# Transformer layer: attention and convolution branches, gated mix, gated feed-forward, norms

A Trainium2 kernel in Tile, and a series of changes to it. Each change is traced through the code, then its result is given.

The kernel computes one layer for 256 rows of width 1024. `x` for the first products and the weight matrices arrive from `wpack` in chunks of up to 2048 columns, held in `raw` tiles with four slots plus four early homes. ScalarE and VectorE split each operand into an F32R high part and a low remainder, and TensorE forms most products from three matmuls (high by high, high by low, low by high) that accumulate in PSUM. Four `acc` banks and four banks of `QK` fill PSUM at the start, and transposes run as 16-bit DMA transposes of half-words. The reads and writes recorded for each tile give the waits between engines and DMAs, and a slot passes to a new tile after the old tile's last access.

## The inputs

The reference program's inputs, by name, type and shape:

~~~text
x: float32 [1, 256, 1024]
positions: int32 [1, 256]
w_in: float32 [1, 1024, 5120]
b_gate: float32 [1, 2048]
w_attn_out: float32 [1, 512, 1024]
conv_w_mix: float32 [1, 3, 512]
w_conv_out: float32 [1, 512, 1024]
w_o: float32 [1, 1024, 1024]
ln1_g: float32 [1, 1024]
ln1_b: float32 [1, 1024]
w_up: float32 [1, 1024, 5632]
conv_w_ffn: float32 [1, 3, 5632]
w_down: float32 [1, 2816, 1024]
ln2_g: float32 [1, 1024]
ln2_b: float32 [1, 1024]
~~~

## The kernel

This version passes the check below. Parts that the changes do not touch are left out, as marked.

~~~python
import math
from contextlib import ExitStack
import concourse.bass as bass
import concourse.tile as tile
from concourse import mybir
from concourse._compat import with_exitstack
F32 = mybir.dt.float32
F32R = mybir.dt.float32r
BF16 = mybir.dt.bfloat16
I32 = mybir.dt.int32
U16 = mybir.dt.uint16
AF = mybir.ActivationFunctionType
ALU = mybir.AluOpType
P = 128
S = 256
D = 1024
KT = D // P
H = 8
HD = 64
AW = 512
CW = 512
DFF = 2816
NP = DFF // P
ALPHA = 2.0 ** 0.25
EPS = 1e-5
SCALE = 1.0 / math.sqrt(HD)
NEG = -1e30
INV_FREQ = [1.0, 0.1939227432012558, 0.03760603070259094, 0.007292664609849453,
            0.0014142135623842478, 0.00027424818836152554, 5.318295734468848e-05,
            1.0313385246263351e-05]
TWO_PI = 6.283185307179586
PI_LO = 3.1415925
MAGIC = 12582912.0
def two_pi_parts(n, bits):
    parts, rest = [], TWO_PI
    for _ in range(n):
        e = math.floor(math.log2(rest))
        q = 2.0 ** (e - bits + 1)
        c = math.floor(rest / q) * q
        parts.append(c)
        rest -= c
    parts.append(rest)
    return parts
CHUNK = 2048
PIECES = {0: (0, 256, 768, 1280, 1792), 1: (0, 768, 1792), **{c: (0, 1024, 2048) for c in range(36, 41)}}
OFF_B, OFF_C, OFF_H, OFF_G = 3 * AW, 3 * AW + CW, 3 * AW + 2 * CW, 3 * AW + 3 * CW
TAIL = 8
LAST = 4
DOWNS = {3: 2, 4: 1, 5: 2, 6: 2, 7: 1, 8: 2, 9: 2, 10: 2}
def ffn_order():
    out, d = [], 0
    for c in range(NP // 2):
        out.extend(("up", c, v) for v in range(4))
        for _ in range(DOWNS.get(c, 0)):
            out.append(("dn", d, 0))
            d += 1
    out.extend(("dn", i, 0) for i in range(d, NP))
    assert d == NP - TAIL
    return out
def plan():
    chunks, units, first = [], [], {}
    def chunk(*us):
        c, off = len(chunks), 0
        chunks.append([])
        for k, n, blocks in us:
            chunks[c].append(len(units))
            units.append((c, off, k, n, blocks))
            off += k * n
        assert off <= CHUNK
    def mark(name):
        first[name] = len(units)
    def rows(w, k):
        chunk(*[(1, D, [(w, k + u, k + u + 1, 0, D)]) for u in range(2)])
# ... lines 74 to 78 left out
    for off in (OFF_H, OFF_C, OFF_B):
        mark(off)
        for half in range(2):
            chunk(*[(2, 512, [("w_in", k, k + 1, off, off + 512) for k in (4 * half + 2 * u, 4 * half + 2 * u + 1)])
                    for u in range(2)])
    for nb in range(4):
        mark(("g", nb))
        for half in range(2):
            chunk(*[(2, 512, [("w_in", k, k + 1, OFF_G + nb * 512, OFF_G + nb * 512 + 512)
                              for k in (4 * half + 2 * u, 4 * half + 2 * u + 1)]) for u in range(2)])
    for nh in range(2):
        for nm in ("co", "ao"):
# ... lines 91 to 93 left out
    for k in range(0, 8, 2):
        rows("w_o", k)
    order = ffn_order()
    for o in range(0, len(order), 2):
        us = []
        for e, (kind, c, v) in enumerate(order[o:o + 2]):
            if kind == "up":
                first.setdefault(("up", c), len(units) + e)
                us.append((2, 512, [("w_up", k, k + 1, a + (2 * c + i) * P, a + (2 * c + i + 1) * P)
                                    for k in (2 * v, 2 * v + 1) for i in range(2) for a in (0, DFF)]))
            else:
                first["dn", c] = len(units) + e
                us.append((1, D, [("w_dn", c, c + 1, 0, D)]))
        chunk(*us)
    return chunks, units, first
def transfers(chunks, units):
    out, at = [], 0
    for c, us in enumerate(chunks):
        end = units[us[-1]][1] + units[us[-1]][2] * units[us[-1]][3]
        cuts = PIECES.get(c, (0, end))
        assert cuts[-1] == end
        out.append([])
# ... lines 116 to 120 left out
def layer_kernel(ctx: ExitStack, tc: tile.TileContext, x, wpack, cpack, b_gate, ln1_g, ln1_b, ln2_g, ln2_b, out):
    nc = tc.nc
    cst = ctx.enter_context(tc.tile_pool(name="cst", bufs=1))
    big = ctx.enter_context(tc.tile_pool(name="big", bufs=1))
    wp = ctx.enter_context(tc.tile_pool(name="wp", bufs=1))
    tmp = ctx.enter_context(tc.tile_pool(name="tmp", bufs=1))
    psum = ctx.enter_context(tc.tile_pool(name="psum", bufs=4, space=bass.MemoryType.PSUM))
    single = ExitStack()
    ps_pool = single.enter_context(tc.tile_pool(name="qk", bufs=2, space=bass.MemoryType.PSUM))
    ctx.enter_context(tc.manual_schedule())
    def acc_bank(name):
        return psum.tile([P, 512], F32, tag="acc", name=name)
    def ps_bank(name):
        return ps_pool.tile([P, 512], F32, tag="ps", name=name)
    def scratch(shape, name, bufs=None, tag="scr"):
        return tmp.tile(shape, F32, tag=tag, name=name, bufs=bufs or 5)
    halves = None
    xr = None
    RAW_BUFS, HL_BUFS = 4, 11
    RAW_HOMES = {4: "d8", 5: "e8", 6: "rows", 7: "x"}
    EARLY = RAW_BUFS + len(RAW_HOMES)
    chunks, plan_units, U = plan()
    blocks = transfers(chunks, plan_units)
    units = [dict(chunk=c, off=off, shape=(k, n), h=None, l=None) for c, off, k, n, _ in plan_units]
    raws = []
    hold = []
    def issue_dma(c):
        c = min([c] + hold)
        while len(raws) <= c and len(raws) < len(chunks):
            i = len(raws)
            if i in RAW_HOMES:
                t = big.tile([P, CHUNK], F32, tag=RAW_HOMES[i], name=f"raw{i}")
            else:
                t = wp.tile([P, CHUNK], F32, tag="raw", name=f"raw{i}", bufs=RAW_BUFS)
            raws.append(t)
            for j, (a, b, off) in enumerate(blocks[i]):
                queue = nc.scalar if i == 0 and j % 2 else nc.sync
                queue.dma_start(t[:, a:b], wpack[off:off + P * (b - a)].rearrange("(p n) -> p n", p=P))
    def issue_ready():
        while len(raws) < len(chunks) and all(units[u]["l"] is not None for u in chunks[len(raws) - RAW_BUFS]):
            n = len(raws)
            issue_dma(n)
            if len(raws) == n:
                return
    def load_xr():
        nonlocal xr
        xr = big.tile([P, 2, D], F32, tag="x", name="xr")
        nc.sync.dma_start(xr, x[0].rearrange("(t p) d -> p t d", p=P))
    LAST_UNITS = [U["dn", i] for i in range(NP - LAST, NP)]
    negmean = cst.tile([P, LAST], F32, name="negmean")
    def alloc(u, part, tag):
        k, n = units[u]["shape"]
        units[u][part] = wp.tile([P, k, n], F32R, tag=tag, name=f"{tag}{u}", bufs=HL_BUFS)
    def split_start(u):
        issue_dma(units[u]["chunk"] + RAW_BUFS - 1)
        alloc(u, "h", "wh")
        alloc(u, "l", "wl")
        return units[u]["h"], units[u]["l"]
# ... lines 179 to 188 left out
    MEAN_AHEAD = 3
    def row_mean(u):
        j = LAST_UNITS.index(u)
        raw = raw_of(u)[:, 0]
        nc.scalar.activation(raw, raw, AF.Copy, accum_out=negmean[:, j:j + 1])
        nc.gpsimd.tensor_scalar(negmean[:, j:j + 1], negmean[:, j:j + 1], -1.0 / D, None, op0=ALU.mult)
    def split_l(u):
        alloc(u, "l", "wl")
# ... lines 197 to 202 left out
    def raw_of(u):
        un = units[u]
        k, n = un["shape"]
        return raws[un["chunk"]][:, un["off"]:un["off"] + k * n].rearrange("p (k n) -> p k n", k=k)
    def split_part(u, k0, k1, eng=None):
        un = units[u]
        hl_split(un["h"][:, k0:k1], un["l"][:, k0:k1], raw_of(u)[:, k0:k1], eng)
    def split(u, eng=None):
        if u < len(units) and units[u]["h"] is None:
            split_start(u)
            split_part(u, 0, units[u]["shape"][0], eng)
        elif u < len(units) and units[u]["l"] is None:
            split_l(u)
    def low(l, src, h):
        nc.vector.tensor_tensor(l, src, h.bitcast(F32), op=ALU.subtract)
    def hl_split(h, l, src, eng=None):
        nc.scalar.activation(h, src, AF.Copy)
        (eng or nc.vector).tensor_tensor(l, src, h.bitcast(F32), op=ALU.subtract)
    issue_dma(1)
    warm = acc_bank("warm")
    def warm_up(n):
        some = nc.const_aps.tensor(1.0, (P, P), BF16)
        for i in range(n):
            nc.tensor.matmul(warm[:, 0:P], some, some, start=True, stop=True)
    warm_up(31)
    mask = scratch([P, 512], "mask", tag="fc", bufs=2)
    for c in range(3):
        nc.gpsimd.memset(mask[:, c * P:(c + 1) * P], 0.0)
    nc.gpsimd.affine_select(out=mask[:, 256:384], in_=mask[:, 256:384], compare_op=ALU.is_ge, fill=NEG, base=0,
                            pattern=[[-1, P]], channel_multiplier=1)
    nc.gpsimd.affine_select(out=mask[:, 0:128], in_=mask[:, 0:128], compare_op=ALU.is_ge, fill=NEG, base=0,
                            pattern=[[-1, P]], channel_multiplier=1)
    MASK = [mask[:, 0:128], mask[:, 128:384]]
    PCOL = [slice(0, 128), slice(128, 384)]
    neghalf = cst.tile([P, 1], F32, name="neghalf")
    nc.gpsimd.memset(neghalf, -0.5)
    neghalf2 = cst.tile([P, 1], F32, name="neghalf2")
    invf = cst.tile([P, 8], F32, name="invf")
    for i, f in enumerate(INV_FREQ):
        nc.gpsimd.memset(invf[:, i:i + 1], f)
    consts = cst.tile([P, 146 + 2 * KT], F32, name="consts")
    nc.sync.dma_start(consts, cpack)
    posi = consts[:, 144:146].bitcast(I32)
    LN1G, LN1B = (consts[:, 146 + i * KT:146 + (i + 1) * KT] for i in range(2))
    xT = big.tile([P, KT, 2, S], F32R, tag="xT", name="xT")
    xh, xl = xT[:, :, 0], xT[:, :, 1]
    def w_ffn(tap, j):
        return consts[:, tap * 44 + j:tap * 44 + j + 1]
    def w_mix(tap, j):
        return consts[:, 132 + tap * 4 + j:133 + tap * 4 + j]
    cs = cst.tile([P, 2, 2, 8], F32, name="cs")
    RT = {}
# ... lines 255 to 279 left out
    def mm3(o, ah, al, bh, bl, start, stop):
        nc.tensor.matmul(o, ah, bh, start=start, stop=False)
        nc.tensor.matmul(o, ah, bl, start=False, stop=False)
        nc.tensor.matmul(o, al, bh, start=False, stop=stop)
    def unit_rows(u, k0, banks, ah, al, first, last, ts=(0, 1)):
        un = units[u]
        nk = un["shape"][0]
        for t in ts:
            for k in range(nk):
                mm3(banks[t], ah[:, k0 + k, t * P:(t + 1) * P], al[:, k0 + k, t * P:(t + 1) * P],
                    un["h"][:, k, :], un["l"][:, k, :], first and k == 0, last and k == nk - 1)
    LA = 4
    MIXW = (0, 0, 0, 0)
    MIXS = (10, 10, 8, 11)
    YH = (5, 6, 7, 8, 8, 9, 10, 10, 11, 11, 12, 13, 13, 14, 14, 15, 16, 17, 17, 18, 18, 18, 18, 18)
    YL = (4, 5, 6, 7, 8, 8, 9, 10, 10, 11, 11, 11, 12, 13, 13, 14, 14, 16, 17, 17, 18, 18, 18, 18)
    QK = [ps_pool.tile([P, 2, AW], F32, tag="qk", name=f"qk{t}") for t in range(2)]
    qkH = qkHT = None
    qkT = big.tile([P, 2, 2, KT, P], F32R, tag="b16", name="qkT")
    vpt = big.tile([P, 3584], F32R, tag="c16", name="vpt")
    vp = vpt[:, 0:2048].rearrange("p (t g n) -> p t g n", t=2, g=4)
    PT = vpt[:, 2048:3584].rearrange("p (a j n) -> p a j n", a=2, j=2)
    aT = yT = None
    def qk_plain(t, m):
        nonlocal qkH
        if qkH is None:
            qkH = big.tile([P, 2, 2, 2 * AW], U16, tag="rows", name="qkH")
# ... lines 307 to 321 left out
    def qk_transpose(t):
        nonlocal qkHT
        if qkHT is None:
            qkHT = big.tile([P, 2, 16, P], U16, tag="x", name="qkHT")
        nc.sync.dma_start_transpose(qkHT[:, t], qkH[:, t].rearrange("p w n -> p (w n)"))
    QW = {}
# ... lines 328 to 335 left out
    def qk_part(a, e, t):
        return qkT[:, a, t].rearrange("p (m g) q -> p m (g q)", m=2)[:, :, e * 256:(e + 1) * 256]
    def qk_h(e, t):
        nc.scalar.activation(qk_part(0, e, t), QW[e, t], AF.Copy)
    def qk_l(e, t):
        low(qk_part(1, e, t), QW[e, t], qk_part(0, e, t))
    SB, SM, PR = {}, {}, {}
    def scores(ps):
        for p in ps:
            SB[p] = [ps_bank(f"s{p}_{j}") for j in range(2)]
        for p in ps:
            for t in (1, 0):
                for a, b in ((0, 0), (0, 1), (1, 0))[::2 - t]:
                    for j in range(2):
                        hs = slice(j * HD, (j + 1) * HD)
                        o = SB[p][j][:, t * 256:t * 256 + 256].rearrange("p (a n) -> p a n", a=2)
                        k = qkT[hs, b, :, 4 + p] if t == 1 else qkT[hs, :, 0, 4 + p]
                        if t == 0 and a == 1:
                            o, k = o[:, 0], qkT[hs, 0, 0, 4 + p]
                        nc.tensor.matmul(o, qkT[hs, a, t, p], k, start=a == b, stop=a == 1)
    def masked(p):
        st = tmp.tile([P, 16], F32, tag="st", name=f"st{p}", bufs=4)
        if p == 2:
            SM["late"] = big.tile([P, 2, 2, 384], F32, tag="rows", name="sm23")
# ... lines 360 to 386 left out
    def words(p):
        return PR[p][0].rearrange("p j n -> p (j n)").bitcast(U16).rearrange("p (n h) -> p h n", h=2)
    def probs_halves(p):
        nonlocal halves
        if p == 0:
            halves = big.tile([P, 2, 1536], U16, tag="x", name="halves")
        nc.vector.tensor_copy(halves[:, 0].rearrange("p (h n) -> p h n", h=2), words(p))
    def probs_T(p):
        nc.sync.dma_start_transpose(halves[:, 1].rearrange("p (m q) -> p m q", q=P), halves[:, 0])
    def probs_words(p):
        src = halves[:, 1].rearrange("p (h n) -> p h n", h=2)
        if STEPS["wE"][p]:
            nc.vector.tensor_copy(words(p), src)
        else:
            nc.scalar.activation(words(p).rearrange("p h n -> p n h"), src.rearrange("p h n -> p n h"), AF.Copy)
    def probs_h(p):
        nc.scalar.activation(PT[:, 0], PR[p][0], AF.Copy)
    def probs_l(p):
        low(PT[:, 1], PR[p][0], PT[:, 0])
    def attend(p):
        o = PR[p, "o"] = [ps_bank(f"av{p}_{j}").rearrange("p (a s) -> p a s", a=2) for j in range(2)]
        for j in range(2):
            js = slice(j * P, (j + 1) * P)
            nc.tensor.matmul(o[j], vp[:, 0, p, js], PT[:, :, j, 0:256], start=True, stop=False)
            nc.tensor.matmul(o[j][:, :, P:S], vp[:, 1, p, js], PT[:, :, j, 256:384], start=False, stop=True)
    def attend_out(p):
        PR[p, "c"] = [scratch([P, 2, S], f"ac{p}_{j}") for j in range(2)]
        for j in range(2):
            nc.scalar.activation(PR[p, "c"][j][0:HD], PR[p, "o"][j][HD:P], AF.Copy)
    def attend_sum(p):
        c, o = PR[p, "c"], PR[p, "o"]
        for j in range(2):
            nc.vector.tensor_tensor(c[0][j * HD:(j + 1) * HD], o[j][0:HD], c[j][0:HD], op=ALU.add)
        nc.vector.tensor_tensor(c[0][:, 0], c[0][:, 0], c[0][:, 1], op=ALU.add)
    def attend_h(p):
        nonlocal aT
        if aT is None:
            aT = big.tile([P, 4, 2, S], F32R, tag="d8", name="aT")
        nc.scalar.activation(aT[:, p, 0, :], PR[p, "c"][0][:, 0], AF.Copy)
    def attend_l(p):
        low(aT[:, p, 1, :], PR[p, "c"][0][:, 0], aT[:, p, 0, :])
    beside = {}
    def at(u, part, f, *a):
        beside.setdefault(u, {}).setdefault(part, []).append((f, a))
    def at_once(u, part, f, *a):
        beside.setdefault(u, {}).setdefault(part, []).insert(0, (f, a))
    done = {"h": 0, "l": 0}
    SPLIT_LAST = U[("up", 0)] + 2
    def slot(u, products=None):
# ... lines 436 to 438 left out
        for f, a in mine.get("pe", []) + mine.get("act", []):
            f(*a)
        ahead = AHEAD[u - C0] if 0 <= u - C0 < len(AHEAD) else (LA + 1, LA)
        while done["h"] <= min(u + ahead[0], SPLIT_LAST):
            if units[done["h"]]["h"] is None:
# ... lines 444 to 453 left out
    def v_parts(t):
        o = vp[:, t].rearrange("p g (a d) -> p g a d", d=HD)
        return o[:, :, 0:4:2], o[:, :, 1:4:2], banks[2][t].rearrange("p (g j d) -> p g j d", g=4, j=2)
    def evac_v():
        for t in range(2):
            h, _, b = v_parts(t)
            nc.scalar.activation(h, b, AF.Copy)
    def v_low(t):
        h, l, b = v_parts(t)
        low(l, b, h)
    def open_ps():
        nonlocal ps_pool
        single.close()
        ps_pool = single.enter_context(tc.tile_pool(name="ps", bufs=4, space=bass.MemoryType.PSUM))
    C0 = U[OFF_H]
    EARLY_SPLITS = C0 + 6
    STEPS = dict(vl=[3, 0],
# ... lines 471 to 504 left out
    AHEAD = list(zip(STEPS["lah"], STEPS["lal"]))
    def on(engine, step, f, *a):
        u, part = divmod(step, 2)
        at(C0 + u, (("act", "act2"), ("first", "dve"))[engine][part], f, *a)
# ... lines 509 to 534 left out
    def x_split(k):
        issue_dma(max(k + RAW_BUFS - 1, min(k, RAW_BUFS) + EARLY - 1))
        if k == 1:
            nc.vector.tensor_copy(xh[:, k, :], raws[k][:, 0:S])
            low(xl[:, k, :], raws[k][:, 0:S], xh[:, k, :])
        else:
            hl_split(xh[:, k, :], xl[:, k, :], raws[k][:, 0:S])
    def qkv_split(k):
        if k < KT:
            x_split(k)
            u = U["qkv"] + 3 * k + 1
            if k < 3:
                split_start(u)
                split_part(u, 0, 1)
                split_part(u, 1, 2)
            split(u)
            split(u + 1)
    def qkv_weights(k, m):
        ua, ub = (units[U["qkv"] + 3 * k + 1 + e] for e in range(2))
        return (ub["h"][:, 0, :], ub["l"][:, 0, :]) if m == 2 else (ua["h"][:, m, :], ua["l"][:, m, :])
    banks = [[QK[t][:, m] for t in range(2)] for m in range(2)] + [[acc_bank(f"v{t}") for t in range(2)]]
    def qkv_passes(k, m, ts, ps):
        wh, wl = qkv_weights(k, m)
        for t in ts:
            for p in ps:
                nc.tensor.matmul(banks[m][t], (xl if p == 2 else xh)[:, k, t * P:(t + 1) * P], wl if p == 1 else wh,
                                 start=k == 0 and p == 0, stop=k == KT - 1 and p == 2)
    def low_last(k, m):
        for p in (0, 2, 1):
            qkv_passes(k, m, (0, 1), (p,))
    w0, wh0, wl0 = (a[:, 0] for a in (raw_of(1), *split_start(1)))
    def first_q(c, ps, n=256):
        cc = slice(c * 256, c * 256 + n)
        for p in ps:
            for t in range(2):
                nc.tensor.matmul(banks[0][t][:, cc], (xl if p == 2 else xh)[:, 0, t * P:(t + 1) * P],
                                 (wl0 if p == 1 else wh0)[:, cc], start=c == 0 and p == 0, stop=False)
    issue_dma(EARLY - 1)
    nc.scalar.activation(xh[:, 0, 0:P], raws[0][:, 0:P], AF.Copy)
    nc.vector.tensor_copy(xh[:, 0, P:S], raws[0][:, P:S])
    nc.vector.tensor_copy(wh0[:, 0:256], w0[:, 0:256])
    nc.vector.tensor_tensor(xl[:, 0, :], raws[0][:, 0:S], xh[:, 0, :].bitcast(F32), op=ALU.subtract)
    first_q(0, (0,))
    nc.scalar.activation(wh0[:, 256:512], w0[:, 256:512], AF.Copy)
    first_q(1, (0,))
    first_q(0, (2,), 512)
    for c in range(2):
        cc = slice(c * 256, c * 256 + 256)
        low(wl0[:, cc], w0[:, cc], wh0[:, cc])
        first_q(c, (1,))
    w1, h1, l1 = (a[:, 1] for a in (raw_of(1), units[1]["h"], units[1]["l"]))
    nc.scalar.activation(h1[:, 0:256], w1[:, 0:256], AF.Copy)
    nc.vector.tensor_copy(h1[:, 256:512], w1[:, 256:512])
    low(l1, w1, h1)
    low_last(0, 1)
    w2, h2, l2 = (a[:, 0] for a in (raw_of(2), *split_start(2)))
    nc.scalar.activation(h2[:, 0:256], w2[:, 0:256], AF.Copy)
    nc.vector.tensor_copy(h2[:, 256:512], w2[:, 256:512])
    low(l2, w2, h2)
    low_last(0, 2)
    qkv_split(1)
    qkv_split(2)
    for k in range(1, KT):
        for m in range(3):
            if KT - 3 <= k < KT - 1 and m < 2:
                split(C0 + 2 * (k - KT + 3) + m)
            if k == 1:
                low_last(k, m)
            elif k < KT - 1:
                qkv_passes(k, m, (0, 1), (0, 1, 2))
            elif m < 2:
                if m == 0:
                    for u in range(C0 + 4, EARLY_SPLITS):
                        split(u)
# ... lines 609 to 618 left out
    CB = {}
    z16 = big.tile([P, 4096], U16, tag="e8", name="z16")
    b16 = big.tile([P, 4096], U16, tag="d8", name="b16")
    def planes(a):
        return a.rearrange("p (w n) -> p w n", w=2)
    def h_copy(t):
        CB["z", t] = scratch([P, 512], f"cz{t}")
        nc.scalar.activation(CB["z", t], CB["h"][t], AF.Copy)
    def z_mul(t):
        nc.vector.tensor_tensor(CB["z", t], CB["c"][t], CB["z", t], op=ALU.mult)
    def z_halves(t):
        dst, src = planes(z16[:, t * 1024:(t + 1) * 1024]), CB["z", t].bitcast(U16).rearrange("p (n w) -> p w n", w=2)
        if STEPS["zhE"][t]:
            nc.vector.tensor_copy(dst, src)
        else:
            nc.scalar.activation(dst, src, AF.Copy)
    def turn(t, a):
        nc.sync.dma_start_transpose(a[:, 2048:].rearrange("p (m t q) -> p m t q", t=2, q=P)[:, :, t], a[:, t * 1024:(t + 1) * 1024])
    def turned(a, pr):
        return planes(a[:, 2048:])[:, :, pr * 512:(pr + 1) * 512].rearrange("p w (e s) -> p w e s", e=2)
    def join(eng, dst, src):
        if eng:
            nc.vector.tensor_copy(dst, src)
        else:
            nc.scalar.activation(dst.rearrange("p w e s -> p e s w"), src.rearrange("p w e s -> p e s w"), AF.Copy)
    def conv1(pr):
        z = CB["z", "T", pr] = scratch([P, 2, S + 2], f"z{pr}", tag="z", bufs=1)
        nc.vector.memset(z[:, :, 0:2], 0.0)
        dst = z.rearrange("p e s -> p (e s)").bitcast(U16).rearrange("p (e s w) -> p w e s", e=2, w=2)[:, :, :, 2:S + 2]
        join(STEPS["c1E"][pr], dst, turned(z16, pr))
    def b_halves(t):
        nc.scalar.activation(planes(b16[:, t * 1024:(t + 1) * 1024]), CB["b"][t].bitcast(U16).rearrange("p (n w) -> p w n", w=2), AF.Copy)
        turn(t, b16)
    def b_words(pr):
        CB["b", pr] = scratch([P, 2, S], f"cb{pr}")
        dst = CB["b", pr].rearrange("p e s -> p (e s)").bitcast(U16).rearrange("p (e s w) -> p w e s", e=2, w=2)
        join(STEPS["bjE"][pr], dst, turned(b16, pr))
    def conv2_act(pr, e):
        if e == 0:
            CB["t", pr] = scratch([P, 2, S], f"ct{pr}")
        nc.scalar.activation(CB["t", pr][:, e], CB["z", "T", pr][:, e, 2:S + 2], AF.Copy, scale=w_mix(2, 2 * pr + e))
    def conv2_dve(pr, e):
        z, t = CB["z", "T", pr], CB["t", pr]
        for tap in (1, 0):
            nc.vector.scalar_tensor_tensor(t[:, e], z[:, e, tap:S + tap], w_mix(tap, 2 * pr + e), t[:, e],
                                           op0=ALU.mult, op1=ALU.add)
    def conv3(pr):
        t = CB["t", pr]
        nc.vector.tensor_tensor(t, CB["b", pr], t, op=ALU.mult)
    def conv4_act(pr):
        nonlocal yT
        if yT is None:
            yT = big.tile([P, 4, 2, S], F32R, tag="e8", name="yT")
        nc.scalar.activation(yT[:, 2 * pr:2 * pr + 2, 0, :], CB["t", pr], AF.Copy)
    def conv4_dve(pr):
        low(yT[:, 2 * pr:2 * pr + 2, 1, :], CB["t", pr], yT[:, 2 * pr:2 * pr + 2, 0, :])
    for t in range(2):
        on(0, STEPS["hc"][t], h_copy, t)
# ... lines 677 to 689 left out
    GB = {}
    gates = None
    def bias_load(nb):
        b = GB["bias", nb] = scratch([P, 512], f"bg{nb}", tag="fc", bufs=2)
        nc.sync.dma_start(b, bass.AP(tensor=b_gate.tensor, offset=b_gate.offset + nb * 512, ap=[[0, P], [1, 512]]))
    def gate_part(nb, t):
        return gates[:, t, nb * 512:(nb + 1) * 512]
    def gate_add(nb, t):
        nonlocal gates
        if gates is None:
            gates = big.tile([P, 2, 2 * D], F32, tag="b16", name="gates")
        nc.vector.tensor_tensor(gate_part(nb, t), GB[nb][t], GB["bias", nb], op=ALU.add)
    def gate(nb, t):
        nc.scalar.activation(gate_part(nb, t), gate_part(nb, t), AF.Sigmoid)
# ... lines 704 to 708 left out
    for nm, off in (("h", OFF_H), ("c", OFF_C), ("b", OFF_B)):
        CB[nm] = [acc_bank(f"{nm}{t}") for t in range(2)]
        for v in range(4):
            slot(U[off] + v, lambda: unit_rows(U[off] + v, 2 * v, CB[nm], xh, xl, v == 0, v == 3))
    ln1 = None
    def load_ln(tag, name, vectors):
        t = big.tile([P, 2, D], F32, tag=tag, name=name)
        for i, g in enumerate(vectors):
            nc.sync.dma_start(t[:, i, :], bass.AP(tensor=g.tensor, offset=g.offset, ap=[[0, P], [1, D]]))
        return t
    def load_ln1():
        nonlocal ln1
        ln1 = load_ln("rows", "ln1", (ln1_g, ln1_b))
# ... lines 722 to 727 left out
    mT = big.tile([P, 2, KT, S], F32R, tag="c16", name="mT")
    mix16 = big.tile([P, 4, 2, 1024], U16, tag="xT", name="mix16")
    Y0, W0 = U["co", 0], U["wo"]
    M = {}
    def mix_mul(t, nh, e):
        m = M[t, nh, "m", e] = scratch([P, 512], f"m{t}{nh}{e}")
        nc.vector.tensor_tensor(m, gate_part(2 * e + nh, t), M.pop((t, nh, e)), op=ALU.mult)
    def mix_add(t, nh):
        m = M[t, nh, "m", 0]
        nc.vector.tensor_tensor(m, m, M.pop((t, nh, "m", 1)), op=ALU.add)
    def mix_half(t, nh, turned):
        return mix16[:, 2 * t + nh, turned]
    def mix_halves(t, nh):
        nc.scalar.activation(planes(mix_half(t, nh, 0)), M.pop((t, nh, "m", 0)).bitcast(U16).rearrange("p (n w) -> p w n", w=2), AF.Copy)
        nc.sync.dma_start_transpose(mix_half(t, nh, 1).rearrange("p (m q) -> p m q", q=P), mix_half(t, nh, 0))
    def mix_words(t, nh):
        w = M[t, nh, "w"] = scratch([P, 512], f"mw{t}{nh}")
        if MIXW[2 * nh + t]:
            nc.vector.tensor_copy(w.bitcast(U16).rearrange("p (n w) -> p w n", w=2), planes(mix_half(t, nh, 1)))
        else:
            nc.scalar.activation(w.bitcast(U16).rearrange("p (n w) -> p n w", w=2), planes(mix_half(t, nh, 1)).rearrange("p w n -> p n w"), AF.Copy)
    def mix_part(a, t, nh):
        return mT[:, a, 4 * nh:4 * nh + 4, t * P:(t + 1) * P]
    def mix_h(t, nh):
        nc.scalar.activation(mix_part(0, t, nh), M[t, nh, "w"].rearrange("p (j t) -> p j t", t=P), AF.Copy)
    def mix_l(t, nh):
        low(mix_part(1, t, nh), M[t, nh, "w"].rearrange("p (j t) -> p j t", t=P), mix_part(0, t, nh))
# ... lines 755 to 762 left out
    Y = {}
    def y_at(s, part, f, *a):
        Y.setdefault((s, part), []).append((f, a))
# ... lines 766 to 800 left out
    pairs = ctx.enter_context(tc.tile_pool(name="pairs", bufs=2, space=bass.MemoryType.PSUM))
    def ps_pair(name):
        return pairs.tile([P, 2, 512], F32, tag="pair", name=name)
    def norm_stats(r, stats, pieces):
        mv = tmp.tile([P, 4], F32, tag="mv", name="mv", bufs=4)
        nc.vector.bn_aggr(mv[:, 0:2], stats[:, 0:pieces, :])
        nc.gpsimd.tensor_tensor(mv[:, 3:4], mv[:, 1:2], neghalf, op=ALU.pow)
        return mv
    def norm_apply(o, r, mv, g, b):
        nc.vector.scalar_tensor_tensor(o, r, mv[:, 0:1], g, op0=ALU.subtract, op1=ALU.mult)
        nc.vector.scalar_tensor_tensor(o, o, mv[:, 3:4], b, op0=ALU.mult, op1=ALU.add)
    x1 = big.tile([P, 2, D], F32, tag="d8", name="x1")
    x1T = big.tile([P, KT, 2, S], F32R, tag="xT", name="x1T")
    def with_eps(stats):
        nc.vector.tensor_scalar(stats[:, 0, 2:3], stats[:, 0, 2:3], EPS * D, None, op0=ALU.add)
    def residual(t, nh, bank, res, r, stats, piece, c0, c1):
        nc.vector.scalar_tensor_tensor(r[:, c0:c1], res[:, t, c0:c1], ALPHA, bank[:, c0 - nh * 512:c1 - nh * 512],
                                       op0=ALU.mult, op1=ALU.add)
        nc.vector.bn_stats(stats[:, piece, :], r[:, c0:c1])
        if piece == 0:
            with_eps(stats)
    def wo_rows(k, t, banks, nhs=(0, 1)):
        un = units[U["wo"] + k]
        for nh in nhs:
            mm3(banks[nh], mT[:, 0, k, t * P:(t + 1) * P], mT[:, 1, k, t * P:(t + 1) * P],
                un["h"][:, 0, nh * 512:(nh + 1) * 512], un["l"][:, 0, nh * 512:(nh + 1) * 512], k == 0, k == 7)
    r1 = [xr[:, t] for t in range(2)]
    st1 = [tmp.tile([P, 4, 6], F32, tag="stats", name=f"stats{t}", bufs=2) for t in range(2)]
    banks = [acc_bank(f"o0{nh}") for nh in range(2)]
    for k in range(8):
        for i in range(2):
            wo_rows(4 * (k // 4) + 2 * (k % 2) + i, 0, banks, (k // 2 % 2,))
        y_slot(16 + k, Y0 + YH[16 + k], Y0 + YL[16 + k])
        if k == 3:
            nc.scalar.activation(neghalf2, neghalf, AF.Silu)
        if k == 5:
            residual(0, 0, banks[0], xr, r1[0], st1[0], 0, 0, 512)
    residual(0, 1, banks[1], xr, r1[0], st1[0], 1, 512, 1024)
    mv0 = norm_stats(r1[0], st1[0], 2)
    assert not beside
    banks = [acc_bank(f"o1{nh}") for nh in range(2)]
    u0 = U[("up", 0)]
    for k in range(4):
        wo_rows(k, 1, banks)
    X1_PIECES = (0, 256, 512, D)
    X1H = {}
    mv1 = [mv0]
    def x1_half(t, i, turned):
        if t not in X1H:
            X1H[t] = big.tile([P, 2, 2048], U16, tag="e8", name=f"x1h{t}")
        return X1H[t][:, turned, 2 * X1_PIECES[i]:2 * X1_PIECES[i + 1]]
    def norm_part(t, i, between=None, *a):
        cc = slice(X1_PIECES[i], X1_PIECES[i + 1])
        if t == 0:
            norm_apply(x1[:, t, cc], r1[t][:, cc], mv1[t], ln1[:, 0, cc], ln1[:, 1, cc])
        else:
            nc.vector.tensor_scalar(x1[:, t, cc], r1[t][:, cc], mv1[t][:, 0:1], mv1[t][:, 3:4], op0=ALU.subtract, op1=ALU.mult)
        if between:
            between(*a)
        nc.scalar.activation(x1_half(t, i, 0).rearrange("p (w n) -> p w n", w=2),
                             x1[:, t, cc].bitcast(U16).rearrange("p (n w) -> p w n", w=2), AF.Copy)
        nc.sync.dma_start_transpose(x1_half(t, i, 1).rearrange("p (m q) -> p m q", q=P), x1_half(t, i, 0))
    def x1_high(t, i):
        n = X1_PIECES[i + 1] - X1_PIECES[i]
        js = slice(X1_PIECES[i] // P, X1_PIECES[i + 1] // P)
        w = scratch([P, n], f"x1w{t}{i}")
        nc.scalar.activation(w.bitcast(U16).rearrange("p (n w) -> p n w", w=2),
                             x1_half(t, i, 1).rearrange("p (w n) -> p n w", w=2), AF.Copy)
        ts, w = slice(t * P, (t + 1) * P), w.rearrange("p (j t) -> p j t", t=P)
        for j in range(js.start, js.stop) if t else ():
            o = w[:, j - js.start]
            nc.scalar.activation(o, o, AF.Identity, scale=LN1G[:, j:j + 1], bias=LN1B[:, j:j + 1])
        nc.scalar.activation(x1T[:, js, 0, ts], w, AF.Copy)
        return x1T[:, js, 1, ts], w, x1T[:, js, 0, ts]
    FT = {}
    PB = {}
    def f_tile(i):
        g = i // 8
        if g not in FT:
            FT[g] = big.tile([P, 8, 2, S], F32R, tag=("b16", "c16", "b16")[g], name=f"f{g}")
        return FT[g][:, i % 8]
    def ffn1_act(i):
        PB["c", i] = scratch([P, 2, S], f"fc{i}", tag="fc", bufs=2)
        for a, j in ((0, i), (1, NP + i)):
            nc.scalar.activation(PB["c", i][:, a], PB[i][:, a * S:(a + 1) * S], AF.Copy, scale=w_ffn(2, j))
# ... lines 886 to 893 left out
    def ffn2_act(i):
        PB["s", i] = scratch([P, S], f"fs{i}")
        nc.scalar.activation(PB["s", i], PB["c", i][:, 0], AF.Silu)
    def ffn2_dve(i):
        PB["f", i] = scratch([P, S], f"ff{i}")
        nc.vector.tensor_tensor(PB["f", i], PB.pop(("s", i)), PB.pop(("c", i))[:, 1], op=ALU.mult)
    def ffn3_act(i):
        nc.scalar.activation(f_tile(i)[:, 0, :], PB["f", i], AF.Copy)
    def ffn3_dve(i):
        ft = f_tile(i)
        nc.vector.tensor_tensor(ft[:, 1, :], PB.pop(("f", i)), ft[:, 0, :].bitcast(F32), op=ALU.subtract)
    UT = {}
    def rows_halves(c, t):
        if c not in UT:
            UT[c] = big.tile([P, 4096], U16, tag=("rows", "x")[c % 2], name=f"up16_{c}")
        half = UT[c][:, t * 1024:(t + 1) * 1024]
        nc.scalar.activation(half.rearrange("p (w n) -> p w n", w=2),
                             PB["rows", c][t].bitcast(U16).rearrange("p (n w) -> p w n", w=2), AF.Copy)
        turned = UT[c][:, 2048:4096].rearrange("p (m t q) -> p m t q", t=2, q=P)
        nc.sync.dma_start_transpose(turned[:, :, t], half)
    def rows_words(c, i, eng):
        PB[2 * c + i] = scratch([P, 512], f"pb{2 * c + i}")
# ... lines 916 to 921 left out
    def nothing(*_):
        pass
    def words_act(i):
        if JOIN[i] == 0:
            rows_words(i // 2, i % 2, 0)
    def words_dve(i):
        if JOIN[i] == 1:
            rows_words(i // 2, i % 2, 1)
    def rows_act(c):
        for t in range(2):
            rows_halves(c, t)
    JOIN = {i: 1 for i in range(NP)}
    FFN = ((nothing, nothing), (ffn1_act, ffn1_dve), (ffn2_act, ffn2_dve), (ffn3_act, ffn3_dve),
# ... lines 935 to 941 left out
    for nh in range(2):
        for k in range(4, 8):
            wo_rows(k, 1, banks, (nh,))
    norm_part(0, 2)
    split_h(u0 + 5)
    split_l(u0 + 4)
    residual(1, 0, banks[0], xr, r1[1], st1[1], 0, 0, 512)
    low(*x1_high(0, 0))
    low(*x1_high(0, 1))
    split_h(u0 + 3)
    split_l(u0 + 5)
    residual(1, 1, banks[1], xr, r1[1], st1[1], 1, 512, 1024)
    last = x1_high(0, 2)
    mv1.append(norm_stats(r1[1], st1[1], 2))
    low(*last)
    split_h(u0 + 6)
    norm_part(1, 0)
    norm_part(1, 1)
    split_l(u0 + 3)
    norm_part(1, 2, split_h, u0 + 7)
    hold.clear()
    issue_ready()
    split_l(u0 + 6)
    split_l(u0 + 7)
    low(*x1_high(1, 0))
    low(*x1_high(1, 1))
    for i, op in enumerate((ALU.mult, ALU.add)):
        nc.vector.tensor_tensor(x1[:, 1], x1[:, 1], ln1[:, i], op=op)
    def block_rows(c, v, t, bank):
        unit_rows(U[("up", c)] + v, 2 * v, {t: bank}, x1T[:, :, 0], x1T[:, :, 1], v == 0, v == 3, ts=(t,))
    dacc = [[acc_bank(f"d{t}{nh}") for nh in range(2)] for t in range(2)]
    def down(i, ts=(0, 1), nhs=(0, 1)):
        un = units[U["dn", i]]
        ft = f_tile(i)
        for t in ts:
            for nh in nhs:
                mm3(dacc[t][nh], ft[:, 0, t * P:(t + 1) * P], ft[:, 1, t * P:(t + 1) * P],
                    un["h"][:, 0, nh * 512:(nh + 1) * 512], un["l"][:, 0, nh * 512:(nh + 1) * 512],
                    i == 0, i == (NP - 1 if t == 0 else NP - LAST - 1))
    def down_on(i, bank, c0, c1):
        un = units[U["dn", i]]
        ft = f_tile(i)
        for a, w in ((0, "h"), (0, "l"), (1, "h")):
            nc.tensor.matmul(bank, ft[:, a, P:2 * P], un[w][:, 0, c0:c1], start=False, stop=a == 1 and i == NP - 1,
                             skip_group_check=True)
    seq = [("h", (c, v + w, t), U[("up", c)] + v + w) for t in range(2) for v in (0, 2) for c in range(2) for w in range(2)]
    half_steps = len(seq)
    for kind, c, v in ffn_order()[8:]:
        seq.append(("u", (c, v), U[("up", c)] + v) if kind == "up" else ("d" if c < NP - TAIL else "t", c, U["dn", c]))
    tail_from = len(seq) - TAIL
    steps = {}
    def step(k, *stages):
        steps.setdefault(k, []).extend(stages)
    def tile_steps(k, i):
        step(k, (5, i))
        for st in (1, 2, 3):
            step(k + st, (st, i))
    for i, k in enumerate((16, 17, 18, 19)):
        tile_steps(k, i)
    for k, (kind, i, u) in enumerate(seq):
        if kind == "u" and i[1] == 3:
            step(k, (4, i[0]))
            for e in range(2):
                tile_steps(k + (2 if i[0] == NP // 2 - 1 else 3) + e, 2 * i[0] + e)
    seen, ahead_of = [], []
    for kind, i, u in seq:
        if u not in seen:
            seen.append(u)
        ahead_of.append(len(seen))
    done = {}
    def wanted(k, n):
        if k < half_steps:
            return min(16, (9, 9, 10)[k - 5] - (n == LA) if k < 8 else k + 3 - (n == LA))
        return ahead_of[min(len(seq) - 1, k + n)]
    def slot(k, stages):
        if k >= half_steps:
# ... lines 1018 to 1037 left out
    for k, (kind, i, u) in enumerate(seq[:tail_from]):
        if k == half_steps:
            hold.clear()
        if kind == "h":
            c, v, t = i
            block_rows(c, v, t, PB["rows", c][t])
            if k == 5:
                low(*x1_high(1, 2))
            if k in (8, 9):
                rows_halves(k - 8, 0)
            if t == 1 and v == 3:
                rows_halves(c, 1)
            if k < 5:
# ... lines 1051 to 1076 left out
    sums = tmp.tile([P, 8], F32, tag="sums", name="sums", bufs=1)
    def seed(c, o, bank, cc):
        nc.vector.scalar_tensor_tensor(o, x1[:, 1, cc], ALPHA, bank, op0=ALU.mult, op1=ALU.add, accum_out=sums[:, c:c + 1])
    cols3 = (slice(0, 512), slice(512, 768), slice(768, D))
    pairs = [ps_pair(f"e{c}") for c in range(2)]
    tail_banks = (dacc[1][0], *(pair[:, 0, 0:256] for pair in pairs))
    r0 = x1[:, 0]
    stats = tmp.tile([P, 4, 6], F32, tag="stats", name="rstats", bufs=2)
    for nh in range(2):
        residual(0, nh, dacc[0][nh], x1, r0, stats, nh, nh * 512, nh * 512 + 512)
    mv = norm_stats(r0, stats, 2)
    seed(0, dacc[1][0], dacc[1][0], cols3[0])
    for c in range(2):
        cc = slice(c * 512, (c + 1) * 512)
        norm_apply(r0[:, cc], r0[:, cc], mv, ln2[:, 0, cc], ln2[:, 1, cc])
        if c == 0:
            for e in (1, 2):
                seed(e, tail_banks[e], dacc[1][1][:, 256 * e - 256:256 * e], cols3[e])
            nc.vector.tensor_tensor(sums[:, 3:4], sums[:, 1:2], sums[:, 2:3], op=ALU.add)
            nc.vector.tensor_scalar(sums[:, 4:5], sums[:, 0:1], sums[:, 3:4], -1.0 / D, op0=ALU.add, op1=ALU.mult)
    nc.sync.dma_start(out[0, 0:P, :], r0)
    for bank, cc in zip(tail_banks, cols3):
        for i in range(NP - LAST, NP):
            down_on(i, bank, cc.start, cc.stop)
    res = wp.tile([P, CHUNK], F32, tag="raw", name="res", bufs=RAW_BUFS)
    stats = tmp.tile([P, 4, 6], F32, tag="stats", name="rstats1", bufs=2)
    mv = tmp.tile([P, 4], F32, tag="mv", name="mv", bufs=4)
    def scaled(c):
        nc.vector.scalar_tensor_tensor(res[:, cols3[c]], tail_banks[c], sums[:, 4:5], ln2[:, 0, cols3[c]],
                                       op0=ALU.add, op1=ALU.mult)
    for piece, bank in enumerate((tail_banks[0][:, 0:256], tail_banks[0][:, 256:512], *tail_banks[1:])):
        nc.vector.bn_stats(stats[:, piece, :], bank)
        if piece == 1:
            with_eps(stats)
        if piece in (1, 2):
            scaled(piece - 1)
    nc.vector.bn_aggr(mv[:, 0:2], stats)
    nc.gpsimd.tensor_tensor(mv[:, 3:4], mv[:, 1:2], neghalf, op=ALU.pow)
    scaled(2)
    for cc in (slice(0, 256), slice(256, 640), slice(640, D)):
        nc.vector.scalar_tensor_tensor(res[:, cc], res[:, cc], mv[:, 3:4], ln2[:, 1, cc], op0=ALU.mult, op1=ALU.add)
        nc.sync.dma_start(out[0, P:2 * P, cc], res[:, cc])
_INS = ['x', 'b_gate', 'ln1_g', 'ln1_b', 'ln2_g', 'ln2_b']
# ... lines 1120 to 1137 left out
def kernel(**inputs):
# ... lines 1139 to 1143 left out
    for name, a in {**{n: np.ascontiguousarray(inputs[n]) for n in _INS}, **packed(inputs)}.items():
        arrays[f"in_{name}"] = a
        aps[name] = nc.dram_tensor(f"in_{name}", a.shape, mybir.dt.from_np(a.dtype), kind="ExternalInput").ap()
    o = nc.dram_tensor("out_0", (1, S, D), F32, kind="ExternalOutput").ap()
# ... lines 1148 to 1152 left out
~~~

## The check

Each version is built for the chip and then run in the instruction-level simulator with its race detector on. The run must end, and the outputs must be finite and agree with the reference within bounds. A version can fail by a data race (a PSUM bank conflict among them), a semaphore race, a deadlock, NaN or inf, wrong values, a read of memory that it has not written, or a refusal by the build. The simulator fills memory that was never written with NaN and refuses most reads of bytes that still belong to an earlier tile. Tile gives a tile its slot at its first write; tiles of one tag take their slots in the order in which the code first writes them, while other ready work may be reordered; a deadlock over slots is found when the kernel is built.

## Change 1, to the kernel above

~~~diff
--- before.py
+++ after.py
@@ -224,7 +224,7 @@
         some = nc.const_aps.tensor(1.0, (P, P), BF16)
         for i in range(n):
             nc.tensor.matmul(warm[:, 0:P], some, some, start=True, stop=True)
-    warm_up(31)
+    warm_up(24)
     mask = scratch([P, 512], "mask", tag="fc", bufs=2)
     for c in range(3):
         nc.gpsimd.memset(mask[:, c * P:(c + 1) * P], 0.0)
@@ -563,25 +563,28 @@
         for p in (0, 2, 1):
             qkv_passes(k, m, (0, 1), (p,))
     w0, wh0, wl0 = (a[:, 0] for a in (raw_of(1), *split_start(1)))
-    def first_q(c, ps, n=256):
+    def first_q(c, p, ts=(0, 1), n=256):
         cc = slice(c * 256, c * 256 + n)
-        for p in ps:
-            for t in range(2):
-                nc.tensor.matmul(banks[0][t][:, cc], (xl if p == 2 else xh)[:, 0, t * P:(t + 1) * P],
-                                 (wl0 if p == 1 else wh0)[:, cc], start=c == 0 and p == 0, stop=False)
+        for t in ts:
+            nc.tensor.matmul(banks[0][t][:, cc], (xl if p == 2 else xh)[:, 0, t * P:(t + 1) * P],
+                             (wl0 if p == 1 else wh0)[:, cc], start=t == 1 and c == 0 and p == 0, stop=False)
+    def first_raw(t):
+        nc.tensor.matmul(banks[0][t][:, 0:256], raws[0][:, t * P:(t + 1) * P], w0[:, 0:256], start=True, stop=False)
     issue_dma(EARLY - 1)
     nc.scalar.activation(xh[:, 0, 0:P], raws[0][:, 0:P], AF.Copy)
     nc.vector.tensor_copy(xh[:, 0, P:S], raws[0][:, P:S])
     nc.vector.tensor_copy(wh0[:, 0:256], w0[:, 0:256])
     nc.vector.tensor_tensor(xl[:, 0, :], raws[0][:, 0:S], xh[:, 0, :].bitcast(F32), op=ALU.subtract)
-    first_q(0, (0,))
+    first_raw(0)
+    first_q(0, 0, (1,))
     nc.scalar.activation(wh0[:, 256:512], w0[:, 256:512], AF.Copy)
-    first_q(1, (0,))
-    first_q(0, (2,), 512)
+    first_q(1, 0)
+    first_q(1, 2, (0,))
+    first_q(0, 2, (1,), 512)
     for c in range(2):
         cc = slice(c * 256, c * 256 + 256)
         low(wl0[:, cc], w0[:, cc], wh0[:, cc])
-        first_q(c, (1,))
+        first_q(c, 1, (1,) if c == 0 else (0, 1))
     w1, h1, l1 = (a[:, 1] for a in (raw_of(1), units[1]["h"], units[1]["l"]))
     nc.scalar.activation(h1[:, 0:256], w1[:, 0:256], AF.Copy)
     nc.vector.tensor_copy(h1[:, 256:512], w1[:, 256:512])
~~~

The change cuts `warm_up` from 31 to 24 products and computes columns 0:256 of `banks[0][0]` for k = 0 with one F32 matmul, `first_raw(0)`, in place of three split products. Two things are to be checked: whether each column of both `banks[0]` banks receives every product exactly once after its bank's `start=True`, and whether `first_raw(0)` reads `raws[0]` only after the DMA pieces it needs have landed.

`banks[0][t]` is `QK[t][:, 0]`, 512 F32 columns, one 2 KiB bank. In `banks[0][0]`, `first_raw(0)` writes columns 0:256 with `start=True`, which clears the written bits of the whole bank. `first_q(1, 0)` then overwrites 256:512, and `first_q(1, 2, (0,))` and the loop's p = 1 call for c = 1 add there.

In `banks[0][1]`, `start=t == 1 and c == 0 and p == 0` is true only in `first_q(0, 0, (1,))`. Columns 256:512 follow with p = 0, all 512 with p = 2, and both halves with p = 1. The choice `(1,) if c == 0 else (0, 1)` keeps t = 0 out of 0:256. So one quarter holds one full product, and the other three hold p = 0, 2, 1 once each.

`first_raw(0)` reads columns 0:128 and 256:512 of `raws[0]`. The cuts place these in transfer 0:256 on `nc.sync` and 256:768 on `nc.scalar`, both issued by `issue_dma(1)`. Each writes columns that the matmul reads, so it waits for both completions. `warm_up(24)` writes only `warm`.

Verdict: it passes the check.

Result: the version passed the check.

## Change 2, to the kernel above

~~~diff
--- before.py
+++ after.py
@@ -28,6 +28,7 @@
 INV_FREQ = [1.0, 0.1939227432012558, 0.03760603070259094, 0.007292664609849453,
             0.0014142135623842478, 0.00027424818836152554, 5.318295734468848e-05,
             1.0313385246263351e-05]
+ORDERED = mybir.DependencyInfo(mybir.DependencyClass.Sync, mybir.DependencyReason.DATA)
 TWO_PI = 6.283185307179586
 PI_LO = 3.1415925
 MAGIC = 12582912.0
@@ -42,7 +43,7 @@
     parts.append(rest)
     return parts
 CHUNK = 2048
-PIECES = {0: (0, 256, 768, 1280, 1792), 1: (0, 768, 1792), **{c: (0, 1024, 2048) for c in range(36, 41)}}
+PIECES = {0: (0, 256, 512, 768, 1280, 1792), 1: (0, 768, 1792), **{c: (0, 1024, 2048) for c in range(36, 41)}}
 OFF_B, OFF_C, OFF_H, OFF_G = 3 * AW, 3 * AW + CW, 3 * AW + 2 * CW, 3 * AW + 3 * CW
 TAIL = 8
 LAST = 4
@@ -224,7 +225,7 @@
         some = nc.const_aps.tensor(1.0, (P, P), BF16)
         for i in range(n):
             nc.tensor.matmul(warm[:, 0:P], some, some, start=True, stop=True)
-    warm_up(31)
+    warm_up(24)
     mask = scratch([P, 512], "mask", tag="fc", bufs=2)
     for c in range(3):
         nc.gpsimd.memset(mask[:, c * P:(c + 1) * P], 0.0)
@@ -563,25 +564,24 @@
         for p in (0, 2, 1):
             qkv_passes(k, m, (0, 1), (p,))
     w0, wh0, wl0 = (a[:, 0] for a in (raw_of(1), *split_start(1)))
-    def first_q(c, ps, n=256):
-        cc = slice(c * 256, c * 256 + n)
-        for p in ps:
-            for t in range(2):
-                nc.tensor.matmul(banks[0][t][:, cc], (xl if p == 2 else xh)[:, 0, t * P:(t + 1) * P],
-                                 (wl0 if p == 1 else wh0)[:, cc], start=c == 0 and p == 0, stop=False)
+    lo, hi = slice(0, 256), slice(256, 512)
+    def first_raw():
+        for t in range(2):
+            nc.tensor.matmul(banks[0][t][:, lo], raws[0][:, t * P:(t + 1) * P], w0[:, lo], start=True, stop=False)
+    def first_q(p):
+        for t in range(2):
+            nc.tensor.matmul(banks[0][t][:, hi], (xl if p == 2 else xh)[:, 0, t * P:(t + 1) * P],
+                             (wl0 if p == 1 else wh0)[:, hi], start=False, stop=False)
     issue_dma(EARLY - 1)
     nc.scalar.activation(xh[:, 0, 0:P], raws[0][:, 0:P], AF.Copy)
     nc.vector.tensor_copy(xh[:, 0, P:S], raws[0][:, P:S])
-    nc.vector.tensor_copy(wh0[:, 0:256], w0[:, 0:256])
+    first_raw()
     nc.vector.tensor_tensor(xl[:, 0, :], raws[0][:, 0:S], xh[:, 0, :].bitcast(F32), op=ALU.subtract)
-    first_q(0, (0,))
-    nc.scalar.activation(wh0[:, 256:512], w0[:, 256:512], AF.Copy)
-    first_q(1, (0,))
-    first_q(0, (2,), 512)
-    for c in range(2):
-        cc = slice(c * 256, c * 256 + 256)
-        low(wl0[:, cc], w0[:, cc], wh0[:, cc])
-        first_q(c, (1,))
+    nc.scalar.activation(wh0[:, hi], w0[:, hi], AF.Copy)
+    first_q(0)
+    first_q(2)
+    low(wl0[:, hi], w0[:, hi], wh0[:, hi])
+    first_q(1)
     w1, h1, l1 = (a[:, 1] for a in (raw_of(1), units[1]["h"], units[1]["l"]))
     nc.scalar.activation(h1[:, 0:256], w1[:, 0:256], AF.Copy)
     nc.vector.tensor_copy(h1[:, 256:512], w1[:, 256:512])
~~~

The change computes columns 0:256 of both `banks[0]` banks for k = 0 with F32 matmuls on raw data, drops that half's weight split, cuts chunk 0 more finely, shortens `warm_up` and defines `ORDERED`. Two things are to be checked: whether `first_q(0)` overwrites columns 256:512 after `first_raw` alone sets `start=True`, and whether nothing reads the unwritten columns 0:256 of `wh0` and `wl0`.

`first_raw` writes columns 0:256 of `banks[0][0]` and `banks[0][1]` with `start=True`. The Trainium skill, in "PSUM — Partial Sum Buffer", says that such a matmul clears the written bits of the whole 2 KiB bank and sets those of its own columns. Matmuls run in issue order, so `first_q(0)` with `start=False` meets clear bits in 256:512 and overwrites. `first_q(2)` and `first_q(1)` then add, which gives the three products once. From k = 1 on, `start=k == 0 and p == 0` is false, so all 512 columns accumulate.

`wh0` and `wl0` are row 0 of unit 1's two tiles. The new `first_q` reads them only through `hi`, `wh0` after the ScalarE copy and `wl0` after `low(wl0[:, hi], ...)` has written that half. The other reader of row 0 would be `qkv_weights(0, 0)`. For k = 0 only `low_last(0, 1)` and `low_last(0, 2)` run, which take row 1 of unit 1 and unit 2, and the loop starts at k = 1.

The extra cut keeps 1792 as its end, so the assertion in `transfers` holds, and `ORDERED` has no user.

Verdict: it passes the check.

Result: the version passed the check.

## Change 3, on top of change 2

~~~diff
--- before.py
+++ after.py
@@ -28,7 +28,6 @@
 INV_FREQ = [1.0, 0.1939227432012558, 0.03760603070259094, 0.007292664609849453,
             0.0014142135623842478, 0.00027424818836152554, 5.318295734468848e-05,
             1.0313385246263351e-05]
-ORDERED = mybir.DependencyInfo(mybir.DependencyClass.Sync, mybir.DependencyReason.DATA)
 TWO_PI = 6.283185307179586
 PI_LO = 3.1415925
 MAGIC = 12582912.0
@@ -43,7 +42,7 @@
     parts.append(rest)
     return parts
 CHUNK = 2048
-PIECES = {0: (0, 256, 512, 768, 1280, 1792), 1: (0, 768, 1792), **{c: (0, 1024, 2048) for c in range(36, 41)}}
+PIECES = {0: (0, 256, 768, 1280, 1792), 1: (0, 768, 1792), **{c: (0, 1024, 2048) for c in range(36, 41)}}
 OFF_B, OFF_C, OFF_H, OFF_G = 3 * AW, 3 * AW + CW, 3 * AW + 2 * CW, 3 * AW + 3 * CW
 TAIL = 8
 LAST = 4
@@ -225,7 +224,7 @@
         some = nc.const_aps.tensor(1.0, (P, P), BF16)
         for i in range(n):
             nc.tensor.matmul(warm[:, 0:P], some, some, start=True, stop=True)
-    warm_up(24)
+    warm_up(31)
     mask = scratch([P, 512], "mask", tag="fc", bufs=2)
     for c in range(3):
         nc.gpsimd.memset(mask[:, c * P:(c + 1) * P], 0.0)
~~~

The change removes the unused `ORDERED`, merges chunk 0's pieces 256:512 and 512:768 into one transfer, and raises `warm_up` from 24 to 31 products. Two things are to be checked: whether `transfers` and the packed `wpack` still agree on every piece's offset and width, and whether `first_raw` waits for the whole transfer that carries `w0[:, lo]`.

`issue_dma` takes each `(a, b, off)` from `blocks`, which `transfers` builds from `PIECES`, and reads `P * (b - a)` elements at `off`. Chunk 0 now has widths 256, 512, 512 and 512, without gap or overlap, and the last cut stays 1792 as the assertion requires. The `PIECES` line becomes exactly the one printed in the kernel at the top. Neither diff touches `plan`, `transfers` or the packing, so offsets and widths are the ones that kernel is given with.

`first_raw` reads `raws[0][:, t * P:(t + 1) * P]`, inside 0:256, and `w0[:, lo]`, columns 256:512. The second range lies in transfer 256:768, index 1, on `nc.scalar`. That one instruction writes the columns read, so the matmul depends on the instruction as a whole. The Trainium skill, in "DMA: Bandwidth & Descriptors", says only the full count of 16 means that all data has landed, and that count is what completes the dependency.

`ORDERED` had no user, and the seven added warm-up products write only `warm[:, 0:P]`.

Verdict: it passes the check.

Result: the version passed the check.
